# A change to a kernel

A Trainium2 kernel in Tile. Each change is traced through the code before it is run; then its result is given, and at the end why.

## The inputs

From the reference program:

~~~python
D_MODEL = 1024
BATCH = 1
SEQ = 256
DEPTH = 2
CHUNK = 64
Q_BLOCK = 128
PLE_DIM = 256
MLA_HEADS = 4
MLA_NOPE = 64
MLA_ROPE = 32
MLA_V = 64
MLA_Q_RANK = 192
MLA_KV_RANK = 128
ROPE_THETA = 10000.0
DIFF_HEADS = 4
DIFF_QK = 64
DIFF_V = 2 * DIFF_QK
SB_HEADS = 4
SB_D = 64
REL_BUCKETS = 32
REL_MAX_DIST = 128
N_EXPERTS = 16
N_GROUPS = 4
EXPERTS_PER_GROUP = N_EXPERTS // N_GROUPS
TOP_K = 2
D_EXPERT = 512
MLA_IN = MLA_Q_RANK + MLA_KV_RANK + MLA_ROPE
DIFF_IN = 2 * DIFF_HEADS * 2 * DIFF_QK + DIFF_HEADS * DIFF_V
SB_IN = 3 * SB_HEADS * SB_D
D_IN = MLA_IN + DIFF_IN + SB_IN
D_MIX = MLA_HEADS * MLA_V + DIFF_HEADS * DIFF_V + SB_HEADS * SB_D
DEEPNORM_ALPHA = (2 * DEPTH) ** 0.25
DEEPNORM_BETA = (8 * DEPTH) ** -0.25
EPS = 1e-5
NEG_INF = -1e30
GLA_HEADS = 4
GLA_DK = 128
GLA_DV = 128
GLA_QK = GLA_HEADS * GLA_DK
GLA_V = GLA_HEADS * GLA_DV
GLA_GATE_RANK = 16
GLA_GATE_NORM = 16.0
GLA_CHUNK = 64
GMLP_GROUPS = 4
GMLP_GROUP_CH = 128
GMLP_CHUNK = 128
MOBA_HEADS = 4
def setup_inputs(seed=0):
    out = dict(first_inputs(seed))
    for name, value in second_inputs(seed + 1).items():
        if name != "x":
            out[name + "_2"] = value
    return out
def setup_inputs(seed=0):
    import zlib
    import numpy as np
    out = dict(_drawn_inputs(seed))
    spreads = {}
    factors = {'mla_q_norm': 8.0,
     'mla_kv_norm': 4.767,
     'w_gate_up_2': 2.763,
     'b_gate_2': 7.772,
     'gla_norm_w_2': 27.333,
     'gmlp_ln_g_2': 51.629,
     'gmlp_ln_b_2': 48.596,
     'gmlp_b_s_2': 2.992}
    for name, (base, spread) in spreads.items():
        noise = np.random.default_rng([zlib.crc32(name.encode()), seed]).standard_normal(out[name].shape)
        drawn = base * np.exp(spread * noise) if base else spread * noise
        out[name] = __import__('jax').numpy.asarray(drawn.astype(out[name].dtype))
    for name, factor in factors.items():
        out[name] = (out[name] * factor).astype(out[name].dtype)
    return out
~~~

## The kernel

This version passes the check below. Parts that the changes do not touch are left out, as marked.

~~~python
import math
from contextlib import ExitStack
import numpy as np
import concourse.bass as bass
import concourse.tile as tile
from concourse import mybir
F32 = mybir.dt.float32
F32R = mybir.dt.float32r
BF16 = mybir.dt.bfloat16
I32 = mybir.dt.int32
AF = mybir.ActivationFunctionType
OP = mybir.AluOpType
# ... lines 13 to 15 left out
D = 1024
KD = 8
NE = 16
# ... lines 19 to 23 left out
O2 = dict(gq=0, gk=512, gv=1024, gg=1536, glr=2048, gu=2064, gvv=2576, mq=3088, mk=3600, mv=4112, gl=4624)
# ... lines 25 to 28 left out
def t5_thresholds():
    import jax
    import jax.numpy as jnp
# ... lines 32 to 37 left out
def level_order():
    tau = t5_thresholds()
    order, theta = [15], [-1e9]
    for j in range(14, -1, -1):
        order.append(j)
        theta.append(float(-tau[j] + 1))
    for j in range(1, 16):
        order.append(16 + j)
        theta.append(float(tau[j - 1]))
# ... lines 47 to 50 left out
def make_consts():
    cols = []
    def put(name, a):
        a = np.asarray(a, np.float32).reshape(128, -1)
        CONST_COLS[name] = (sum(c.shape[1] for c in cols), a.shape[1])
        cols.append(a)
# ... lines 57 to 75 left out
    half = np.arange(16, dtype=np.float32)
# ... lines 77 to 82 left out
    return np.ascontiguousarray(np.concatenate(cols, 1))
def tiled(w, cols):
    k = w.shape[0] // 128
    parts = [np.ascontiguousarray(w[:, a:b].reshape(k, 128, b - a).transpose(1, 0, 2)).reshape(-1) for a, b in cols]
    return np.concatenate(parts)
N2 = [(0, 512), (512, 1024)]
def prep(inp):
    g = {k: np.asarray(v) for k, v in inp.items()}
# ... lines 91 to 101 left out
    a["w_gate"] = np.concatenate([tiled(g["w_gate"][l, e], [(0, 512)]) for l in range(L) for e in range(NE)])
    a["w_up"] = np.concatenate([tiled(g["w_up"][l, e], [(0, 512)]) for l in range(L) for e in range(NE)])
    a["w_down"] = np.concatenate([tiled(g["w_down"][l, e], N2) for l in range(L) for e in range(NE)])
    a["ple_proj"] = np.concatenate([tiled(g["ple_proj"][l], N2) for l in range(L)])
    a["ple_gate"] = np.concatenate([tiled(g["ple_gate"][l], N2) for l in range(L)])
    a["w_in2"] = np.concatenate([tiled(g["w_in_2"][l], [(o, o + n) for _, o, n in W2_ORDER]) for l in range(L)])
# ... lines 108 to 114 left out
    a["rb"] = g["router_b"].reshape(1, 16)
    a["wgu"] = np.concatenate([g["w_gate_up_2"], g["b_gate_2"][:, None, :]], 1)
    a["wsT"] = g["gmlp_w_s_2"].transpose(0, 3, 1, 2)
    order, _ = level_order()
    rel = g["rel_bias"]
    a["lev"] = np.stack([rel[np.asarray(order)], rel[np.asarray([order[0]] + order[:-1])]])
    cols = []
    for l in range(L):
        qn = np.pad(g["mla_q_norm"][l], (0, 64)).reshape(2, 128).T
        cols += [qn, g["mla_kv_norm"][l][:, None], g["diff_subln"][l][:, None], g["gla_norm_w_2"][l][:, None],
                 g["gmlp_b_s_2"][l].T]
    a["pcol"] = np.concatenate(cols, 1)
    a["lnp"] = np.stack([np.stack([np.concatenate([g[f"ln{i}_{c}" + s][l] for c in "gb"]) for l in range(L) for i in (1, 2)])
                         for s in ("", "_2")]).reshape(8, 2048)
    a["gln"] = np.stack([np.concatenate([g["gmlp_ln_g_2"][l], g["gmlp_ln_b_2"][l]]) for l in range(L)])
    a["lam"] = np.stack([np.concatenate([g["diff_lambda_" + n][l] for n in ("q1", "k1", "q2", "k2")]) for l in range(L)])
    a["const"] = make_consts()
    return {k: np.ascontiguousarray(v) for k, v in a.items()}
PC = dict(qn=0, kvn=2, subln=3, gnw=4, bs=5)
PCW = 9
def bcast_rows(ap, n=128):
    return bass.AP(tensor=ap.tensor, offset=ap.offset, ap=[[0, n]] + [list(q) for q in ap.ap[1:]])
import bisect
def np_rearrange(m, pattern, **sizes):
    left, right = (s.strip() for s in pattern.split("->"))
    def groups(s):
        out, cur = [], None
        for tok in s.replace("(", " ( ").replace(")", " ) ").split():
            if tok == "(":
                cur = []
            elif tok == ")":
                out.append(cur)
                cur = None
            elif cur is not None:
# ... lines 149 to 152 left out
    gl, gr = groups(left), groups(right)
    size, full = dict(sizes), []
    for g, n in zip(gl, m.shape):
        known = 1
        free = None
# ... lines 158 to 162 left out
        if free is not None:
            size[free] = n // known
        full += [(a, size[a]) for a in g]
    names = [a for a, _ in full]
    v = m.reshape([n for _, n in full]).transpose([names.index(a) for g in gr for a in g])
    return v.reshape([int(np.prod([size[a] for a in g])) for g in gr])
_MIRROR = {}
SB, PS, DR = 0, 1, 2
class VT:
    count = 0
    def __init__(self, rec, pool, space, shape, dtype, name, tag, bufs, cls=None):
        self.cls = cls
        self.rec, self.pool, self.space, self.shape, self.dtype = rec, pool, space, tuple(shape), dtype
        self.name, self.tag, self.bufs, self.real = name, tag, bufs, None
        self.key = (id(pool), tag or name)
        self.left = 0
        self.free = 0.0
        self.acc = []
        rec.bufs[self.key] = bufs
        if self.shape not in _MIRROR:
            _MIRROR[self.shape] = np.arange(int(np.prod(shape)), dtype=np.int32).reshape(shape)
        self.width = int(np.prod(shape[1:]))
    def get(self):
        if self.real is None:
            kw = dict(tag=self.tag, bufs=self.bufs) if self.tag else {}
            self.real = self.pool.tile(list(self.shape), self.dtype, name=self.name, **kw)
        return self.real
class V:
    __slots__ = ("t", "m", "chain", "dtype")
    def __init__(self, t, m, chain, dtype):
        self.t, self.m, self.chain, self.dtype = t, m, chain, dtype
# ... lines 194 to 196 left out
    def __getitem__(self, k):
        return V(self.t, self.m[k], self.chain + (("i", k),), self.dtype)
    def rearrange(self, pat, **kw):
        return V(self.t, np_rearrange(self.m, pat, **kw), self.chain + (("r", (pat, kw)),), self.dtype)
    def to_broadcast(self, shape):
        return V(self.t, np.broadcast_to(self.m, shape), self.chain + (("b", shape),), self.dtype)
    def bitcast(self, dt):
        return V(self.t, self.m, self.chain + (("c", dt),), dt)
    def real(self):
        a = self.t.get()
        for k, v in self.chain:
# ... lines 208 to 211 left out
            elif k == "b":
                a = a.to_broadcast(list(v))
# ... lines 214 to 216 left out
    def region(self):
# ... lines 218 to 220 left out
        w = t.width
        z = (0,) * (self.m.ndim - 1)
        p0, p1 = int(self.m[(0,) + z]) // w, int(self.m[(-1,) + z]) // w + 1
        g = max(1, (w + 63) // 64)
        b = np.zeros(w // g + 1, np.uint8)
# ... lines 226 to 232 stand in the diff
        self.rec, self.name = rec, name
    def __getattr__(self, fn):
        return lambda *a, **k: self.rec.add(self.name, fn, a, k)
class Pool:
    def __init__(self, rec, real, space, bufs):
        self.rec, self.real, self.space, self.bufs = rec, real, space, bufs
    def tile(self, shape, dtype, name, tag=None, bufs=None, cls=None):
        t = VT(self.rec, self.real, self.space, shape, dtype, name, tag, bufs or self.bufs, cls)
        return V(t, _MIRROR[t.shape], (), dtype)
QUOTA = {"dense": 4}
ENGINES = ("tensor", "vector", "scalar", "gpsimd", "sync")
TICK = 10240 / 3
# ... lines 245 to 251 stand in the diff
        if self.sink is not None:
# ... lines 253 to 259 stand in the diff
        ins = [a for a in list(args[1:]) + [v for k, v in kw.items() if k not in ("out", "accum_out")] if isinstance(a, V)]
        outs = [a for a in outs if isinstance(a, V)]
# ... lines 262 to 268 stand in the diff
        for views, w in ((ins, False), (outs, True)):
            for v in views:
                t = v.t
                if t not in o.tiles:
                    o.tiles.append(t)
                r = v.region()
                for q, r2, w2 in t.acc:
                    if (w or w2) and q is not o and r[0] < r2[1] and r2[0] < r[1] and r[2] & r2[2]:
                        deps.add(q.i)
                if w:
                    t.acc = [x for x in t.acc if not (r[0] <= x[1][0] and x[1][1] <= r[1] and not (x[1][2] & ~r[2]))]
                t.acc.append((o, r, w))
        o.deps = deps
# ... lines 282 to 301 stand in the diff
        for o in ops:
            o.wait = len(o.deps)
            for d in o.deps:
                users[d].append(o)
        slots = {k: [0.0] * n for k, n in self.bufs.items()}
        count = {k: np.zeros(len(ops) + 1, np.int32) for k in self.bufs}
        last = {}
        for o in ops:
            for t in o.new:
                t.first = o.i
            for t in o.tiles:
# ... lines 313 to 345 stand in the diff
                    if t.cls and live.get(t.cls, 0) >= QUOTA[t.cls]:
                        return None
                    if count[t.key][front:t.first].max() >= self.bufs[t.key]:
                        return None
                f = slots[t.key]
# ... lines 351 to 366 stand in the diff
                if best is None or c < best[1] - slack:
                    best = (o, c, s)
                if c <= now + 1:
                    break
            return best
        while len(seq) < len(ops):
            best = None
            for e, lst in ready.items():
                if not lst:
                    continue
                if e not in best_of:
                    best_of[e] = pick(e)
                c = best_of[e]
                if c is not None and (best is None or c[1] < best[1]):
                    best = c
            if best is None:
                stuck = [(o.i, o.eng, o.fn, o.src, [(t.name, t.tag, len(slots[t.key])) for t in o.new]) for l in ready.values() for o in l][:20]
                raise RuntimeError(f"no order found at {len(seq)} of {len(ops)}: {stuck}")
# ... lines 385 to 391 stand in the diff
                    if t.cls:
                        live[t.cls] = live.get(t.cls, 0) + 1
                    if t.first > front:
                        count[t.key][front:t.first] += 1
                    best_of.clear()
            dur = o.dur
            if o.eng == "tensor":
                tick = int(s / TICK)
                if cols.get(tick - 1, 0.0) < 3060:
                    dur = 2 * o.dur
                cols[tick] = cols.get(tick, 0.0) + o.cols
            elif o.table and table not in o.table:
# ... lines 404 to 412 stand in the diff
            if o.nbytes:
                dma = max(dma, end + 1200.0) + o.nbytes / 345.0
                end = dma + 900.0
            o.end, o.s = end, s
            seq.append(o)
            done[o.i] = True
            if o.i == front:
                front += int(np.argmin(done[front:]))
                best_of.clear()
            for t in o.tiles:
                t.left -= 1
                t.free = max(t.free, end)
                if not t.left:
                    bisect.insort(slots[t.key], t.free + 60.0)
                    if t.cls:
                        live[t.cls] -= 1
                    best_of.clear()
            for u in users[o.i]:
                if o.nbytes:
                    r = end + 100.0
                elif u.eng != o.eng:
                    r = end + o.lat
                elif o.eng in ("vector", "scalar", "gpsimd"):
                    r = end + 130.0
                else:
                    r = end
                rtime[u.i] = max(rtime[u.i], r)
# ... lines 440 to 452 stand in the diff
        x = self.call(o.eng, o.fn, o.args, o.kw)
        DUMP.append((x.ins.name if hasattr(x, 'ins') else str(x), o.s, o.dur, o.eng, o.fn, o.i, o.src))
    def call(self, eng, fn, args, kw):
        r = lambda a: a.real() if isinstance(a, V) else a
        return getattr(getattr(self.tc.nc, eng), fn)(*[r(a) for a in args], **{k: r(v) for k, v in kw.items()})
    def run(self):
        import time
        t0 = time.time()
        seq = self.order()
        print('order', time.time() - t0, len(seq), self.span)
        with self.tc.manual_schedule():
            for o in seq:
                if o.fn == "if":
                    n = self.tc.nc.values_load(o.args[0].real(), min_val=0, max_val=S)
                    with self.tc.If(n > o.args[1]):
                        for c in o.body:
                            self.call(*c)
                else:
                    self.issue(o)
SLACK = {"vector": 150.0, "scalar": 150.0}
def cost(o, ins, outs):
    o.nbytes, o.cols, o.table = 0, 0.0, ()
    size = lambda v: v.m.size // v.m.shape[0]
    n = size(outs[0]) if outs else 1
    psum = any(v.t.space == PS for v in ins + outs)
    if o.fn == "dma_start":
        o.nbytes = (outs[0] if outs else ins[0]).m.size * 4
        return {"sync": 450.0, "scalar": 60.0}.get(o.eng, 1000.0), 0.0
    if o.eng == "tensor":
        if o.fn == "transpose":
            k = ins[0].shape[0]
            o.cols = 4.0 * k if False else 2.0 * k
            return 109.0 if k > 64 else 80.0, 200.0
        lhsT = o.args[1]
        m, rows = lhsT.shape[1], lhsT.shape[0] / 128
        if lhsT.dtype == F32R:
            d = max(0.4222 * n, 107.0 if m > 64 else 54.0)
        elif lhsT.dtype == BF16:
# ... lines 491 to 493 left out
        o.cols = d * 2.4 * rows
        return d, 200.0
    if o.eng == "scalar":
        if o.fn == "activation":
            o.table = TABLES.get(o.args[2].name if len(o.args) > 2 else o.kw["func"].name, ())
        d = 0.84 * n + (75.0 if psum else 95.0)
        return d + (93.0 if "accum_out" in o.kw else 0.0), 210.0
    if o.eng == "vector":
        two = o.fn in ("tensor_tensor", "tensor_add", "tensor_sub", "tensor_mul", "scalar_tensor_tensor", "bn_stats", "tensor_reduce",
                       "reciprocal")
        if o.fn in ("tensor_reduce", "bn_stats", "bn_aggr"):
            n = size(ins[0])
        if o.fn == "reciprocal":
# ... lines 507 to 510 left out
def trace_src():
    import sys
    f, out = sys._getframe(3), []
    while f is not None and len(out) < 3 and f.f_code.co_name != "build":
# ... lines 515 to 517 left out
class XT:
    def __init__(self, hi, lo):
        self.hi, self.lo = hi, lo
class HV:
    def __init__(self, f, k):
        self.f, self.k = f, k
    def __getitem__(self, key):
        _, h, n = key
        return self.f[h // 2].rearrange("p (h n) -> p h n", n=256)[0:self.k, h % 2, n]
class Model:
    def __init__(self, tc, A, ctx):
        self.nc, self.A = Recorder(tc), A
        def pool(n, kind=SB, **k):
            return Pool(self.nc, ctx.enter_context(tc.tile_pool(name=n, bufs=1, **k)), kind, 1)
        self.cp = pool("const")
        self.ring = pool("ring")
# ... lines 534 to 539 left out
    def nm(self, s):
        self.n += 1
        return f"{s}_{self.n}"
    def ps(self, name="ps", cls=None):
        return self.pp.tile([128, 512], F32, name=self.nm(name), tag="ps", bufs=8, cls=cls)
    def t2k(self, name, dt=F32, bufs=21):
        return self.work.tile([128, 512], dt, name=self.nm(name), tag="t2k", bufs=bufs)
    def sm(self, cols, name="sm", dt=F32):
        assert cols <= 64
        if cols > 16:
            return self.small.tile([128, cols], dt, name=self.nm(name), tag="sm64", bufs=6)
        return self.small.tile([128, cols], dt, name=self.nm(name), tag="sm", bufs=40)
    def x4(self, name, shape=(128, 4, 256)):
        return self.acts.tile(list(shape), F32R, name=self.nm(name), tag="x4", bufs=12)
    def xT(self, name, nt=2):
        return XT([self.x4(name) for _ in range(nt)], [self.x4(name) for _ in range(nt)])
    def htile(self, name):
        return self.acts.tile([128, 2, 1024], F32, name=self.nm(name), tag="h", bufs=2)
    def wblock(self, ap, off, kt, nb):
        nc = self.nc
        out = []
        step = min(kt, 1024 // nb)
        for c in range(0, kt, step):
            kk = min(step, kt - c)
            raw = self.ring.tile([128, 1024], F32, name=self.nm("raw"), tag="raw", bufs=5)
            hi = self.ring.tile([128, 1024], F32R, name=self.nm("whi"), tag="whi", bufs=6)
            lo = self.ring.tile([128, 1024], F32R, name=self.nm("wlo"), tag="wlo", bufs=6)
            w = kk * nb
            nc.sync.dma_start(raw[:, :w], bass.AP(tensor=ap.tensor, offset=ap.offset + off + c * nb,
                                                  ap=[[kt * nb, 128], [1, w]]))
            nc.scalar.copy(hi[:, :w], raw[:, :w])
            nc.vector.tensor_sub(lo[:, :w], raw[:, :w], hi[:, :w])
            out.append((hi[:, :w].rearrange("p (k n) -> p k n", n=nb), lo[:, :w].rearrange("p (k n) -> p k n", n=nb), c, kk))
        return out
    def mm_ops(self, x, w):
        ops = []
        for hi, lo, c, kk in w:
            for j in range(kk):
                k = c + j
                ops += [(x.hi[k // 4][:, k % 4], hi[:, j]), (x.lo[k // 4][:, k % 4], hi[:, j])]
            for j in range(kk):
                k = c + j
                ops += [(x.hi[k // 4][:, k % 4], lo[:, j])]
        return ops
    def mm_tok(self, ps, x, w, t, nb, start=True, stop=True):
        ops = self.mm_ops(x, w)
        for i, (xx, ww) in enumerate(ops):
            self.nc.tensor.matmul(ps[:, :nb], xx[:, t * 128:(t + 1) * 128], ww[:, :nb],
                                  start=start and i == 0, stop=stop and i == len(ops) - 1)
    def mm_feat(self, out, x, w, c0, m):
        ops = self.mm_ops(x, w)
        for i, (xx, ww) in enumerate(ops):
            self.nc.tensor.matmul(out, ww[:, c0:c0 + m], xx, start=(i == 0), stop=(i == len(ops) - 1))
    def split_ps(self, hi, lo, ps, scale=None):
        nc = self.nc
        if scale is None:
            nc.scalar.copy(hi, ps)
            nc.vector.tensor_sub(lo, ps, hi)
# ... lines 598 to 624 stand in the diff
        return t
    def layernorm(self, acc, resid, lnp, hnew, x, t, alpha=ALPHA):
        nc = self.nc
        tt = [self.t2k("lnt") for _ in range(2)]
        st = self.sm(12, "st")
        for n in range(2):
            sl = slice(n * 512, n * 512 + 512)
            nc.vector.scalar_tensor_tensor(tt[n], resid[:, t, sl], alpha, acc[n], op0=OP.mult, op1=OP.add)
            nc.vector.bn_stats(st[:, n * 6:n * 6 + 6], tt[n])
        mv = self.sm(2, "mv")
        nc.vector.bn_aggr(mv, st.rearrange("p (a b) -> p a b", b=6))
        rs = self.rsqrt(mv[:, 1:2], 1e-5, 1)
        for n in range(2):
# ... lines 638 to 640 left out
            nc.vector.scalar_tensor_tensor(hnew[:, t, sl], tt[n], rs, lnp[:, 1024 + n * 512:1536 + n * 512],
                                           op0=OP.mult, op1=OP.add)
            if x is not None:
                self.feat(hnew[:, t, sl], x, n, t)
    def setup(self):
        nc, A = self.nc, self.A
# ... lines 647 to 649 left out
        self.c = {k: ct[:, o:o + n] for k, (o, n) in CONST_COLS.items()}
# ... lines 651 to 663 left out
        pos = self.cp.tile([128, 2, 2], I32, name="pos")
# ... lines 665 to 672 left out
        ki = self.sm(64, "ki", I32)
# ... lines 674 to 676 left out
        c1 = float(np.float32(6.28125))
        rest = 2 * math.pi - c1
        c2 = float((np.array([rest], np.float32).view(np.uint32) & np.uint32(0xFFFFF000)).view(np.float32)[0])
        c3 = float(np.float32(rest - c2))
        r = ang
        for cc in (c1, c2, c3):
            r2 = self.sm(64, "rr")
            nc.vector.scalar_tensor_tensor(r2, kf, -cc, r, op0=OP.mult, op1=OP.add)
            r = r2
        PI, TP, LIM = math.pi, 2 * math.pi, 3.1415925
        def wrap(v):
            for cmp, sgn, lim in ((OP.is_gt, -TP, PI), (OP.is_lt, TP, -PI)):
# ... lines 689 to 698 left out
        nc.vector.tensor_scalar(rc, r, PI / 2, None, op0=OP.add)
# ... lines 700 to 707 left out
    def load_x(self):
        nc, A = self.nc, self.A
        x = self.xT("x")
        for i in range(2):
            raw = self.ring.tile([128, 4, 256], F32, name=self.nm("raw"), tag="raw", bufs=5)
            nc.sync.dma_start(raw, A["xT"][:, 4 * i:4 * i + 4])
            nc.scalar.copy(x.hi[i], raw)
            nc.vector.tensor_sub(x.lo[i], raw, x.hi[i])
# ... lines 716 to 718 left out
    def rope(self, dst, src, kind, t, heads):
# ... lines 720 to 722 left out
        s4 = src.rearrange("p h (a b) -> p h a b", a=2)
        a = self.work.tile([128, heads, 2, 16], F32, name=self.nm("ropa"), tag="rop", bufs=6)
        b = self.work.tile([128, heads, 2, 16], F32, name=self.nm("ropb"), tag="rop", bufs=6)
# ... lines 726 to 729 left out
    def attn(self, q, k, scale, mask):
# ... lines 731 to 743 left out
        mx, sm, nm = self.sm(8, "mx"), self.sm(8, "sum"), self.sm(8, "nm")
# ... lines 745 to 747 left out
        nc.vector.tensor_scalar(nm, mx, -scale, None, op0=OP.mult)
# ... lines 749 to 777 left out
        ps = self.ps("pT")
# ... lines 779 to 788 left out
    def feat(self, src, x, n, t, scale=None):
# ... lines 790 to 795 left out
    def setup1(self):
        nc, A = self.nc, self.A
# ... lines 798 to 847 left out
        self.rb = self.cp.tile([128, 16], F32, name="rb")
# ... lines 849 to 863 left out
    def mixers1(self, l, x):
        nc, A = self.nc, self.A
# ... lines 866 to 954 left out
        mx, sm = self.sm(16, "dmx"), self.sm(16, "dsm")
        nm = self.sm(16, "dnm")
# ... lines 957 to 1007 left out
        for t in range(2):
# ... lines 1009 to 1030 left out
            for i in range(2):
                pv = pt.rearrange("p (a b) -> p a b", b=128)[:, 2 * i:2 * i + 2]
                ks = slice(2, 4) if i == 0 else slice(0, 2)
                self.split_ps(mixT.hi[i][:, ks, tsl], mixT.lo[i][:, ks, tsl], pv, sl1)
        w = wb(3)
        sq_, sk_ = self.t2k("sbq"), self.t2k("sbk")
        for i, (a, sc) in enumerate(((sq_, 0.125), (sk_, 1.0))):
# ... lines 1038 to 1051 left out
        for par in range(2):
# ... lines 1053 to 1057 left out
            for j in range(2):
                o = zA[par][:, j * 256:(j + 1) * 256]
                b = zB[par][:, j * 128:(j + 1) * 128]
                kk, qq = sk_[r, j * 256:(j + 1) * 256], sq_[r, j * 256:(j + 1) * 256]
                nc.tensor.matmul(o, kk[:, 0:128], qq, start=False, stop=True, skip_group_check=True)
                nc.tensor.matmul(b, kk[:, 128:256], qq[:, 128:256], start=False, stop=True, skip_group_check=True)
        zs = [(zB[0], 256), (zB[1], 256), (zA[0], 512), (zA[1], 512)]
        sp = []
        for z, n in zs:
# ... lines 1067 to 1071 left out
            nc.vector.scalar_tensor_tensor(e, z, 0.0, e, op0=OP.max, op1=OP.add)
# ... lines 1073 to 1087 left out
        self.split_ps(mixT.hi[1][:, 2:4], mixT.lo[1][:, 2:4], p.rearrange("p (a b) -> p a b", b=256))
        return mixT
    def wo_ln(self, l, h, mixT, keep_tok=True):
        nc, A = self.nc, self.A
        lnp = self.load_lnp(2 * l)
        ww = [self.wblock(A["w_o"], l * D * D + n * D * 512, 8, 512) for n in range(2)]
        hn = self.htile("h1")
        x1 = self.xT("x1")
        acc = {}
        for n in range(2):
            for t in range(2):
                acc[n, t] = self.ps("wo", "dense")
                self.mm_tok(acc[n, t], mixT, ww[n], t, 512)
        for t in range(2):
            self.layernorm([acc[0, t], acc[1, t]], h, lnp, hn, x1, t)
        return hn, x1
    def route(self, x):
        nc = self.nc
        lg = self.sm(32, "lg")
        for t in range(2):
            p = self.ps("router")
            ts = slice(t * 128, t * 128 + 128)
            for k in range(8):
                nc.tensor.matmul(p[:, 0:32], x.hi[k // 4][:, k % 4, ts], self.rw[:, k, :], start=k == 0, stop=True,
                                 skip_group_check=True)
                nc.tensor.matmul(p[:, 0:16], x.lo[k // 4][:, k % 4, ts], self.rw[:, k, 0:16], start=False, stop=True,
# ... lines 1114 to 1118 left out
        nc.vector.tensor_scalar(sc, sc, 0.5, 0.5, op0=OP.mult, op1=OP.add)
        sel = self.sm(32, "sel")
        nc.vector.tensor_tensor(sel.rearrange("p (t e) -> p t e", e=16), sc.rearrange("p (t e) -> p t e", e=16),
                                self.rb[:, None, :].to_broadcast([128, 2, 16]), op=OP.add)
# ... lines 1123 to 1135 left out
        nc.vector.scalar_tensor_tensor(s2, f1, -1e9, sel, op0=OP.mult, op1=OP.add)
# ... lines 1137 to 1147 left out
        gate, den = self.sm(32, "gate"), self.sm(2, "den")
        nc.vector.tensor_mul(gate, sc, pick)
        g3 = gate.rearrange("p (t e) -> p t e", e=16)
        nc.vector.tensor_reduce(den, g3, axis=AX.X, op=OP.add)
# ... lines 1152 to 1156 left out
        nc.tensor.matmul(p[:, 16:32], self.c["sut"], pick[:, 16:32], start=False, stop=True)
        nc.tensor.matmul(p[:, 32:48], self.c["ones"], pick[:, 0:16], start=True, stop=False)
        nc.tensor.matmul(p[:, 32:48], self.c["ones"], pick[:, 16:32], start=False, stop=True)
        slot = self.sm(32, "slot")
        nc.vector.scalar_tensor_tensor(slot, p[:, 0:32], 1.0, pick, op0=OP.add, op1=OP.mult)
        most = self.small.tile([128, 1], I32, name=self.nm("most"), tag="most", bufs=2)
        nc.vector.tensor_reduce(most, p[:, 32:48], axis=AX.X, op=OP.max)
        return gate, slot, most
    def moe_rest(self, l, x, gate, slot, r, cap):
        nc, A = self.nc, self.A
        gr = self.sm(32, "grest")
        nc.vector.scalar_tensor_tensor(gr, slot, float(cap), gate, op0=OP.is_gt, op1=OP.mult)
        for e in range(NE):
            wg = self.wblock(A["w_gate"], (l * NE + e) * D * 512, 8, 512)
            sg = []
            for t in range(2):
                p = self.ps("rg", "dense")
                self.mm_tok(p, x, wg, t, 512)
                a = self.t2k("rg")
                nc.scalar.activation(a, p, AF.Silu)
                sg.append(a)
            wu = self.wblock(A["w_up"], (l * NE + e) * D * 512, 8, 512)
            hT = []
            for t in range(2):
                hT.append(XT(*([self.t2k("rh", F32R).rearrange("p (k t) -> p k t", t=128)] for _ in range(2))))
                p = self.ps("ru", "dense")
                self.mm_tok(p, x, wu, t, 512)
                nc.vector.scalar_tensor_tensor(sg[t], p, gr[:, t * 16 + e:t * 16 + e + 1], sg[t], op0=OP.mult, op1=OP.mult)
                self.feat(sg[t], hT[t], 0, 0)
            for n in range(2):
                wd = self.wblock(A["w_down"], ((l * NE + e) * 2 + n) * 512 * 512, 4, 512)
                for t in range(2):
                    p = self.ps("ry", "dense")
                    self.mm_tok(p, hT[t], wd, 0, 512)
                    sl = slice(n * 512, n * 512 + 512)
                    nc.vector.scalar_tensor_tensor(r[:, t, sl], p, 2.0, r[:, t, sl], op0=OP.mult, op1=OP.add)
    def ple(self, l, x, r):
        nc, A = self.nc, self.A
        ph, pl = (self.t2k(n, F32R).rearrange("p (k t) -> p k t", k=2) for n in ("pTh", "pTl"))
        raw = self.ring.tile([128, 2, 256], F32, name=self.nm("raw"), tag="raw", bufs=5)
        nc.sync.dma_start(raw, A["pT"][l])
        nc.scalar.copy(ph, raw)
        nc.vector.tensor_sub(pl, raw, ph)
        px = XT([ph], [pl])
        for n in range(2):
            w = self.wblock(A["ple_gate"], l * D * D + n * D * 512, 8, 512)
# ... lines 1203 to 1209 left out
            w = self.wblock(A["ple_proj"], l * 256 * D + n * 256 * 512, 2, 512)
            for t in range(2):
                p = self.ps("pp", "dense")
                self.mm_tok(p, px, w, t, 512)
                nc.vector.scalar_tensor_tensor(th[t], th[t], 1.0, p, op0=OP.add, op1=OP.mult)
                sl = slice(n * 512, n * 512 + 512)
                nc.vector.tensor_add(r[:, t, sl], r[:, t, sl], th[t])
    def moe(self, l, h, x, cap=CAP):
        nc, A = self.nc, self.A
        ht = XT([self.x4("hth", (128, 1024)) for _ in range(2)], [self.x4("htl", (128, 1024)) for _ in range(2)])
        for t in range(2):
            nc.scalar.copy(ht.hi[t], h[:, t])
            nc.vector.tensor_sub(ht.lo[t], h[:, t], ht.hi[t])
        gate, slot, most = self.route(x)
# ... lines 1224 to 1230 stand in the diff
        nc.vector.tensor_copy(g2[:, :, 0], gate)
        nc.vector.tensor_sub(g2[:, :, 1], gate, g2[:, :, 0])
        XG, OH = {}, {}
        def onehot(g):
            OH[g] = [self.t2k("oh", F32R).rearrange("p (e s) -> p e s", s=128) for _ in range(2)]
            for t in range(2):
                s = slot[:, t * 16 + g * 4:t * 16 + g * 4 + 4, None].to_broadcast([128, 4, 128])
                nc.vector.tensor_tensor(OH[g][t], s, self.c["iota"][:, None, :].to_broadcast([128, 4, 128]), op=OP.is_equal)
        def gather(g):
            onehot(g)
            XG[g] = [self.x4("xg", (128, 2, 4, 128)) for _ in range(4)]
            for k in range(8):
                p = self.ps("xg")
                for i, src in enumerate((ht.hi, ht.lo)):
                    for t in range(2):
                        nc.tensor.matmul(p[:, i * 256:(i + 1) * 256], src[t][:, k * 128:(k + 1) * 128],
                                         OH[g][t][:, :, 0:64], start=t == 0, stop=t == 1)
                o = XG[g][k // 2][:, k % 2].rearrange("p e (i s) -> p i e s", i=2)
                i = p.rearrange("p (i e s) -> p i e s", i=2, e=4)
                if k % 2:
                    nc.scalar.copy(o, i)
                else:
                    nc.vector.tensor_copy(o, i)
# ... lines 1254 to 1259 stand in the diff
            xg = XG[e // 4]
            p = self.ps("st")
            for t in range(2):
                nc.tensor.transpose(p[:, t * 128:(t + 1) * 128], OH[e // 4][t][:, e % 4].bitcast(F32), self.ident)
            for t in range(2):
                nc.tensor.matmul(p[:, 256:258], OH[e // 4][t][:, e % 4], g2[:, t * 16 + e, :], start=t == 0, stop=t == 1)
            st = self.t2k("st", F32R)[:, 0:256]
            nc.scalar.copy(st, p[:, 0:256])
            gw = self.sm(1, "gw")
            nc.vector.tensor_reduce(gw, p[:, 256:258], axis=AX.X, op=OP.add)
            gu = []
            for i, name in enumerate(("w_gate", "w_up")):
                w = self.wblock(A[name], (l * NE + e) * D * 512, 8, 512)
                p = self.ps("gu", "dense")
                ops = [(c + j, part[:, j]) for hi, lo, c, kk in w for part in (hi, lo) for j in range(kk)]
                for q, (k, ww) in enumerate(ops):
                    nc.tensor.matmul(p, xg[k // 2][:, k % 2, e % 4, :], ww, start=q == 0, stop=q == len(ops) - 1)
# ... lines 1277 to 1286 left out
                                     start=True, stop=True)
            sg, hid = self.t2k("sg")[:, 0:256], self.t2k("hid")[:, 0:256]
            nc.scalar.activation(sg, p[:, 0:256], AF.Silu)
            nc.vector.tensor_mul(hid, sg, p[:, 256:512])
            hT = self.t2k("hT", F32R).rearrange("p (f i s) -> p f i s", i=2, s=64)
# ... lines 1292 to 1312 stand in the diff
        hn, x1 = self.wo_ln(l, h, mixT)
        r, acc = self.moe(l, hn, x1, cap)
        lnp = self.load_lnp(2 * l + 1)
        h2 = self.htile("h2")
        x2 = self.xT("x2")
        for t in range(2):
            self.layernorm([acc[0, t], acc[1, t]], r, lnp, h2, x2, t, alpha=0.5)
        return h2, x2
    def block2(self, l, h, x, last):
        nc, A = self.nc, self.A
        off = l * D * 7696
        wat = {}
        for name, _, n in W2_ORDER:
            wat[name] = (off, n)
            off += D * n
        def wb(name):
            o, n = wat[name]
            return self.wblock(A["w_in2"], o, 8, n)
        pc = self.pcol[:, l * PCW:(l + 1) * PCW]
        gln = [self.t2k("gln") for _ in range(2)]
# ... lines 1333 to 1342 left out
        for t in range(2):
# ... lines 1344 to 1347 left out
            st = self.sm(6)
            nc.vector.bn_stats(st, v)
            mv = self.sm(2)
            nc.vector.bn_aggr(mv, st)
            rs = self.rsqrt(mv[:, 1:2], 1e-5, 1)
            nc.vector.scalar_tensor_tensor(v, v, mv[:, 0:1], gln[0], op0=OP.subtract, op1=OP.mult)
            nc.vector.scalar_tensor_tensor(v, v, rs, gln[1], op0=OP.mult, op1=OP.add)
# ... lines 1355 to 1364 left out
        for t in range(2):
# ... lines 1366 to 1369 left out
            for g in range(4):
                sl = slice(g * 128, g * 128 + 128)
                nc.vector.scalar_tensor_tensor(u[t][:, sl], p[:, sl], pc[:, PC["bs"] + g:PC["bs"] + g + 1], u[t][:, sl],
                                               op0=OP.add, op1=OP.mult)
            self.feat(u[t], bT, 0, t)
        w = wb("glr")
        lr = self.work.tile([17, 256], F32, name=self.nm("lr"), tag="lr", bufs=1)
# ... lines 1377 to 1438 left out
        at = []
        for t in range(2):
            p = self.ps("at")
# ... lines 1442 to 1457 left out
        st = []
# ... lines 1459 to 1569 left out
        acc = {}
        ww = [self.wblock(A["w_out"], l * D * D + n * D * 512, 8, 512) for n in range(2)]
# ... lines 1572 to 1580 left out
        acc = {(n, t): self.ps("ff") for n in range(2) for t in range(2)}
# ... lines 1582 to 1636 left out
~~~

## The check

Each version is built for the chip and then run in the instruction-level simulator with its race detector on. The run must end, and the outputs must be finite and agree with the reference within bounds. A version can fail by a data race, a semaphore race, a deadlock, NaN or inf, wrong values, a read of memory that it has not written, or a refusal by the build. The simulator fills memory that was never written with NaN and refuses most reads of bytes that still belong to an earlier tile. Tile gives a tile its slot at its first write; tiles of one tag take their slots in the order in which the code first writes them, while other ready work may be reordered; a deadlock over slots is found when the kernel is built.

## Change 1, to the kernel above

~~~diff
--- before.py
+++ after.py
@@ -226,7 +226,7 @@
         b[(self.m[0] % w) // g] = 1
         return p0, p1, int.from_bytes(np.packbits(b).tobytes(), "little")
 class Op:
-    __slots__ = ("i", "eng", "fn", "args", "kw", "dur", "lat", "deps", "users", "new", "tiles", "epoch", "wait", "prio", "table", "cols", "body",
+    __slots__ = ("i", "eng", "fn", "args", "kw", "dur", "lat", "deps", "users", "new", "tiles", "epoch", "room", "wait", "prio", "table", "cols", "body",
                  "nbytes", "end", "s", "src")
 class Engine:
     def __init__(self, rec, name):
@@ -245,7 +245,7 @@
 TABLES = {"Exp": ("exp", "ln"), "Tanh": ("exp",), "Ln": ("ln",), "Silu": ("silu",), "Gelu": ("gelu",), "Sin": ("sin",)}
 class Recorder:
     def __init__(self, tc):
-        self.tc, self.ops, self.bufs, self.epoch, self.prio, self.sink = tc, [], {}, 0, 0, None
+        self.tc, self.ops, self.bufs, self.sink = tc, [], {}, None
         self.tensor, self.vector, self.scalar, self.gpsimd, self.sync = (
             Engine(self, n) for n in ("tensor", "vector", "scalar", "gpsimd", "sync"))
     def add(self, eng, fn, args, kw):
@@ -253,7 +253,7 @@
             self.sink.append((eng, fn, args, kw))
             return
         o = Op()
-        o.i, o.eng, o.fn, o.args, o.kw, o.epoch, o.body = len(self.ops), eng, fn, args, kw, self.epoch, None
+        o.i, o.eng, o.fn, o.args, o.kw, o.room, o.body = len(self.ops), eng, fn, args, kw, (), None
         outs = [args[0]] if "out" not in kw else [kw["out"]]
         if kw.get("accum_out") is not None:
             outs.append(kw["accum_out"])
@@ -262,7 +262,7 @@
         self.link(o, ins, outs)
         o.dur, o.lat = cost(o, ins, outs)
         o.src = trace_src()
-        o.prio = o.i + self.prio
+        o.prio = o.i
         self.ops.append(o)
     def link(self, o, ins, outs):
         deps, o.tiles = set(), []
@@ -282,20 +282,22 @@
         o.new = [t for t in o.tiles if not t.left]
         for t in o.tiles:
             t.left += 1
-    def branch(self, value, limit, body):
+    def branch(self, value, limit, body, room):
         o = Op()
-        o.i, o.eng, o.fn, o.args, o.kw, o.epoch = len(self.ops), "all", "if", (value, limit), {}, self.epoch + 1
+        o.i, o.eng, o.fn, o.args, o.kw, o.src = len(self.ops), "branch", "if", (value, limit), {}, "branch"
         self.sink = []
         body()
         o.body, self.sink = self.sink, None
+        own = lambda x: isinstance(x, V) and not x.t.left
+        keys = {x.t.tag: x.t.key for _, _, a, k in o.body for x in list(a) + list(k.values()) if own(x)}
         ins = [value]
         for _, _, a, k in o.body:
             ins += [x for x in list(a) + list(k.values()) if isinstance(x, V) and x.t.left]
         outs = [x for _, _, a, k in o.body for x in a[:1] if isinstance(x, V) and x.t.left]
+        o.room = [(keys[tag], n) for tag, n in room.items()]
         self.link(o, ins, outs)
-        o.dur, o.lat, o.prio, o.nbytes, o.cols, o.table = 600.0, 0.0, o.i, 0, 0.0, ()
+        o.dur, o.lat, o.prio, o.nbytes, o.cols, o.table = 200.0, 0.0, o.i, 0, 0.0, ()
         self.ops.append(o)
-        self.epoch += 2
     def order(self):
         ops = self.ops
         users = [[] for _ in ops]
@@ -313,33 +315,28 @@
                 last[t] = o.i
         for t, e in last.items():
             count[t.key][t.first:e + 1] += 1
+        for o in ops:
+            for k, n in o.room:
+                count[k][o.i] += n
         done = np.zeros(len(ops) + 1, bool)
         front = 0
         held = set()
         live = {}
-        left_epoch = {}
-        for o in ops:
-            left_epoch[o.epoch] = left_epoch.get(o.epoch, 0) + 1
         clock = {e: 0.0 for e in ENGINES}
         dma, table, cols = 0.0, None, {}
-        ready = {e: [] for e in ENGINES + ("all",)}
-        epoch = min(left_epoch)
-        later = {}
+        ready = {e: [] for e in ENGINES + ("branch",)}
         rtime = [0.0] * len(ops)
         seq = []
         best_of = {}
         def push(o):
-            if o.epoch > epoch:
-                later.setdefault(o.epoch, []).append(o)
-            else:
-                bisect.insort(ready[o.eng], o, key=lambda o: o.prio)
-                best_of.pop(o.eng, None)
+            bisect.insort(ready[o.eng], o, key=lambda o: o.prio)
+            best_of.pop(o.eng, None)
         for o in ops:
             if not o.wait:
                 push(o)
         def slot_time(o):
             s = 0.0
-            for t in o.new:
+            for t in o.tiles:
                 if t in held:
                     continue
                 if t.first > front:
@@ -351,16 +348,20 @@
                 if not f:
                     return None
                 s = max(s, f[0])
+            for k, n in o.room:
+                if len(slots[k]) < n:
+                    return None
+                s = max(s, slots[k][n - 1])
             return s
         def pick(e):
             now = clock.get(e, 0.0)
             slack = SLACK.get(e, 0.0)
             best = None
             for o in ready[e][:80]:
-                s = slot_time(o) if o.new else 0.0
+                s = slot_time(o)
                 if s is None:
                     continue
-                s = max(s, rtime[o.i], max(clock.values()) if e == "all" else now)
+                s = max(s, rtime[o.i], now)
                 c = s
                 if e == "scalar" and o.table and table not in o.table:
                     c += 1500.0
@@ -385,7 +386,7 @@
             o, _, s = best
             ready[o.eng].remove(o)
             best_of.pop(o.eng, None)
-            for t in o.new:
+            for t in o.tiles:
                 if t not in held:
                     slots[t.key].pop(0)
                     held.add(t)
@@ -404,9 +405,9 @@
                 dur += 1283.0
                 table = o.table[0]
             end = s + dur
-            if o.eng == "all":
+            if o.eng == "branch":
                 for e in clock:
-                    clock[e] = end
+                    clock[e] = max(clock[e], s) + o.dur
                 best_of.clear()
             else:
                 clock[o.eng] = end
@@ -440,13 +441,6 @@
                 u.wait -= 1
                 if not u.wait:
                     push(u)
-            left_epoch[o.epoch] -= 1
-            while epoch in left_epoch and not left_epoch[epoch]:
-                del left_epoch[epoch]
-                if left_epoch:
-                    epoch = min(left_epoch)
-                    for u in later.pop(epoch, []):
-                        push(u)
         self.span = max(o.end for o in seq)
         return seq
     def issue(self, o):
@@ -598,27 +592,25 @@
         else:
             nc.scalar.activation(hi, ps, AF.Copy if not isinstance(scale, V) else AF.Identity, scale=scale)
             nc.vector.scalar_tensor_tensor(lo, ps, scale, hi, op0=OP.mult, op1=OP.subtract)
-    def rsqrt(self, v, eps, n, mul=None):
+    def rsqrt(self, v, eps, n, mul=1.0):
         nc = self.nc
         x = self.sm(n, "rx")
-        if mul is None:
-            nc.vector.tensor_scalar(x, v, eps, None, op0=OP.add)
-        else:
-            nc.vector.tensor_scalar(x, v, mul, eps, op0=OP.mult, op1=OP.add)
+        nc.vector.tensor_scalar(x, v, mul * 2.0 ** 26, eps * 2.0 ** 26, op0=OP.mult, op1=OP.add)
         i = self.sm(n, "ri", I32)
         nc.vector.tensor_scalar(i, x.bitcast(I32), 1, None, op0=OP.logical_shift_right)
-        y = self.sm(n, "ry")
-        nc.vector.tensor_scalar(y.bitcast(I32), i, -1.0, float(0x5f3759df), op0=OP.mult, op1=OP.add)
-        for _ in range(3):
+        z = self.sm(n, "rz")
+        nc.vector.tensor_scalar(z.bitcast(I32), i, -1.0, float(0x5f3759df - 2 ** 31), op0=OP.mult, op1=OP.add)
+        for k in (3.0, 12.0, 768.0):
             a = self.sm(n, "ra")
-            nc.vector.tensor_mul(a, y, y)
-            b = self.sm(n, "rb")
-            nc.vector.tensor_mul(b, a, x)
-            nc.vector.tensor_scalar(b, b, -0.5, 1.5, op0=OP.mult, op1=OP.add)
-            y2 = self.sm(n, "ry")
-            nc.vector.tensor_mul(y2, y, b)
-            y = y2
-        return y
+            if n == 1:
+                nc.vector.scalar_tensor_tensor(a, z, x, z, op0=OP.mult, op1=OP.mult)
+            else:
+                nc.vector.tensor_mul(a, z, z)
+                nc.vector.tensor_mul(a, a, x)
+            z2 = self.sm(n, "rz")
+            nc.vector.scalar_tensor_tensor(z2, a, -k, z, op0=OP.add, op1=OP.mult)
+            z = z2
+        return z
     def load_lnp(self, row):
         t = self.acts.tile([128, 2048], F32, name=self.nm("lnp"), tag="lnp", bufs=1)
         self.nc.scalar.dma_start(t, bcast_rows(self.A["lnp"][row:row + 1]))
@@ -1224,7 +1216,8 @@
         r = self.htile("r")
         for t in range(2):
             nc.scalar.activation(r[:, t], h[:, t], AF.Copy, scale=2.0 * ALPHA)
-        nc.branch(most[0:1, 0:1], cap, lambda: self.moe_rest(l, x, gate, slot, r, cap))
+        nc.branch(most[0:1, 0:1], cap, lambda: self.moe_rest(l, x, gate, slot, r, cap),
+                  dict(raw=5, whi=6, wlo=6, t2k=10, ps=4, sm64=1))
         if cap < CAP:
             nc.vector.scalar_tensor_tensor(slot, slot, float(cap), slot, op0=OP.is_le, op1=OP.mult)
         g2 = self.small.tile([128, 32, 2], F32R, name=self.nm("g2"), tag="g2", bufs=1)
@@ -1254,6 +1247,23 @@
         gather(0)
         self.ple(l, x, r)
         acc = {(n, t): self.ps("acc") for n in range(2) for t in range(2)}
+        def down(e, st, hT):
+            ys = []
+            for n in range(2):
+                w = self.wblock(A["w_down"], ((l * NE + e) * 2 + n) * 512 * 512, 4, 512)
+                p = self.ps("y")
+                ops = [(c + j, part[:, j]) for hi, lo, c, kk in w for part in (hi, lo) for j in range(kk)]
+                for q, (k, ww) in enumerate(ops):
+                    nc.tensor.matmul(p, hT[:, k].rearrange("p i s -> p (i s)"), ww, start=q == 0, stop=q == len(ops) - 1)
+                yh, yl = self.t2k("yh", F32R), self.t2k("yl", F32R)
+                self.split_ps(yh, yl, p)
+                ys.append((yh, yl))
+            for t in range(2):
+                for n in range(2):
+                    for q in range(2):
+                        nc.tensor.matmul(acc[n, t], st[:, t * 128:(t + 1) * 128], ys[n][q], start=e == 0 and q == 0,
+                                         stop=e == NE - 1 and q == 1)
+        pend = []
         for e in range(NE):
             if e % 4 == 2 and e < 14:
                 gather(e // 4 + 1)
@@ -1292,21 +1302,10 @@
             h3 = hid.rearrange("p (f s) -> p f s", s=64)
             nc.scalar.copy(hT[:, :, 0], h3)
             nc.vector.tensor_sub(hT[:, :, 1], h3, hT[:, :, 0])
-            ys = []
-            for n in range(2):
-                w = self.wblock(A["w_down"], ((l * NE + e) * 2 + n) * 512 * 512, 4, 512)
-                p = self.ps("y")
-                ops = [(c + j, part[:, j]) for hi, lo, c, kk in w for part in (hi, lo) for j in range(kk)]
-                for q, (k, ww) in enumerate(ops):
-                    nc.tensor.matmul(p, hT[:, k].rearrange("p i s -> p (i s)"), ww, start=q == 0, stop=q == len(ops) - 1)
-                yh, yl = self.t2k("yh", F32R), self.t2k("yl", F32R)
-                self.split_ps(yh, yl, p)
-                ys.append((yh, yl))
-            for t in range(2):
-                for n in range(2):
-                    for q in range(2):
-                        nc.tensor.matmul(acc[n, t], st[:, t * 128:(t + 1) * 128], ys[n][q], start=e == 0 and q == 0,
-                                         stop=e == NE - 1 and q == 1)
+            pend.append((e, st, hT))
+            if e:
+                down(*pend.pop(0))
+        down(*pend.pop(0))
         return r, acc
     def block1(self, l, h, x, cap=CAP):
         mixT = self.mixers1(l, x)
~~~

### Trace

1. Hunks in order.
 - `Op.__slots__` gains `room` and keeps `epoch`.
 - `Recorder.__init__` drops `epoch` and `prio`; `add` sets `o.room = ()` and `o.prio = o.i`.
 - `branch` gets a `room` argument, its own engine name "branch", and a list of (key, count) pairs.
 - `order` drops epochs, adds room to `count`, and checks room in `slot_time`. Slots are now taken for any unheld tile in `o.tiles`, not only `o.new`.
 - The branch's clock rule changes.
 - `rsqrt` is rewritten with tiles rx, ri, rz, ra (tag sm, 40 slots).
 - The `moe` call passes `raw=5, whi=6, wlo=6, t2k=10, ps=4, sm64=1`.
 - The down-projection becomes `down(e, st, hT)`, run one expert late through `pend`.

2. Names. Is any removed field still read? The printed `order` no longer uses `left_epoch`, `epoch` or `later`; `o.epoch` is neither set nor read. The branch op sets `src`, `body`, `room`, `dur`, `lat`, `prio`, `nbytes`, `cols` and `table`, and `link` sets `deps`, `tiles` and `new`. The common path reads `o.dur`, `o.table` and `o.nbytes`, all set. Whether a left-out line reads `nc.prio` is not visible.

3. Branch dependences. With the epochs gone, can an op cross the If wrongly? `ins` takes `value` and every body operand with `x.t.left`, so `most`, `x`, `gate`, `slot`, `r` and the identity are linked. `outs` takes `a[:1]`, and the body's outer write is `nc.vector.scalar_tensor_tensor(r[:, t, sl], ...)`, a first argument. Where `cap < CAP`, the later `scalar_tensor_tensor(slot, slot, float(cap), ...)` therefore waits by WAR on the branch. `ple`'s `tensor_add(r...)` waits by WAW, and the initial `activation(r[:, t], ...)` precedes it by RAW. Body-only tiles are not seen by outside ops. Crossing ops touch other tiles, or only read what the body only reads too.

4. Room keys. `keys[tag]` needs each tag among the body's own tiles. `wblock` gives raw, whi and wlo; "rg" and "rh" give t2k; `self.ps` gives ps; `gr = self.sm(32, ...)` has more than 16 columns, so sm64. Every key exists.

5. Is room enough for the body, which Tile will allocate inside the If?
 - `wblock(…, 8, 512)` has step 2, so 4 chunks: 4 raw, 4 whi, 4 wlo. The next block starts after the previous block's matmuls in program order. Six slots cover that: two free, then two released ones.
 - t2k per expert: 2 rg, then 2 rh for each t, making at most 6 live, below 10.
 - ps: one p at a time plus the transposes in `feat`, whose lines are left out apart from its signature; 4 are reserved.
 - sm64: only gr.
 The reservation covers what is visible.

6. Can the list scheduler get stuck on the room? At the branch's position, raw, whi and wlo have no crossing tile: each `wo_ln` block is consumed before `moe`. sm64 has `gate` and `slot` crossing, plus 1, against 6. No t2k from `layernorm` crosses. Program-order count at the branch is thus within each limit.
 An early tile must pass `count[t.key][front:t.first].max() >= self.bufs[t.key]`, and that range now includes the branch's added n, so early tiles cannot eat the reservation. When `front` reaches the branch, all earlier ops are done and `len(slots[k]) < n` is false. `slots[k][n-1]` is then a valid index.

7. `for t in o.tiles` in place of `o.new`. Take the two `bn_stats` writes to `st[:, 0:6]` and `st[:, 6:12]`: disjoint regions, so no dependence, and the second may be picked first. Under the new rule it takes the slot itself, and `held` stops a second pop. `t.first` stays the program-order index, so the count test still speaks of the right range. A read has a dependence on its writer, so an unheld tile is normally an output. Two unheld outputs of one key would pop twice, but printed ops have one output, and `accum_out` goes to a small tile. `best_of.clear()` follows every pop, so no stale choice remains.

8. Clock. For "branch", `clock.get(e, 0.0)` is 0, and `ready` has that key. After it, each engine's clock is `max(clock[e], s) + o.dur`. These numbers only affect ordering; semaphores come from Tile. The real order is one linear issue sequence whose slots are free in that sequence, and the If is issued as one unit with `values_load` before it.

9. `rsqrt` algebra. Let x = 2^26(v·mul + eps). The constant 0x5f3759df − 2^31 is about −5.5e8; subtracting i flips the sign bit of the old guess, so z = −y. For x = 1, i = 0x1fc00000, and the sum is about −1.08e9, inside int32. The largest i, about 1.07e9, gives −1.62e9, still inside. The Trainium skill's VectorE page says compute is fp32 and integers are exact only below 2^24, so rounding of about 128 in the bits appears: a relative 1e-5 in a seed that is already off by 3%, which is harmless.
 - k = 3: (xy² − 3)(−y) = 2y1.
 - k = 12: a = 4xy1², (a − 12)·2y1 = −8y1(3 − xy1²) = −16y2.
 - k = 768: a = 256xy2², (a − 768)(−16y2) = 4096·y2(3 − xy2²) = 8192y3.
 y3 is 1/(2^13·sqrt(v·mul + eps)), so the return is 1/sqrt(v·mul + eps), positive. Three steps take 3.4% to below fp32 rounding.

10. `rsqrt` operands. For n = 1, `scalar_tensor_tensor(a, z, x, z)` uses x as a [128,1] fp32 scalar, legal on VectorE by its page on scalar operands, and x is recorded as an input through `args[1:]`. For n > 1 two `tensor_mul`s do it. Nine small tiles replace twelve. Each z2 is written before the next trip reads it. The default `mul=1.0` serves `self.rsqrt(mv[:, 1:2], 1e-5, 1)`; other callers' `mul` is in left-out lines.

11. Pipelined experts. e = 0: pend = [0], no `down`. e = 1: append 1, `down(0)`. e = 8: `down(7)`. e = 15: `down(14)`, then after the loop `down(15)`. Each expert is run once. `start=e == 0 and q == 0` uses the parameter e, so each acc bank starts once, at expert 0; `stop` falls at expert 15, q = 1, last. WAW on acc keeps that order.
 The tuple binds `st` and `hT` of the right expert, and nothing overwrites those tiles while later ops still count in `t.left`.

12. Lifetimes under the delay. t2k in program order at the end of trip e: OH 2 to 4, st 2, hT 2, sg and hid, yh and yl 4, plus left-out gate/up temporaries: about 14 visible, against 21. x4: ht 4, XG 4, and x's 4 freed after `ple`, so `gather(1)` fits in 12; `down` does not read XG. PSUM: acc 4, then one or two of st, gu or y at a time, out of 8. w_down takes 2 chunks of whi after gu's 4 are consumed.

13. Weighing. No printed line gives a fault. The riskiest access is the If body's tiles sharing slots with work now moved across it; `if len(slots[k]) < n: return None` with the room in `count` closes that. The sign and scale chain of `rsqrt` closes with 8192·2^-13 = 1. What remains is Tile's handling of an If with tiles open across it, and the left-out callers. The forecast is a pass.

Verdict before the run: it passes the check (chance of passing: 80 in 100).

### Result

The version deadlocked.

~~~text
DeadlockException: Deadlock detected!
Tile rg_420_1979 (needed by I-1952, BassTileConditionalBlock from kernel.py::461) is waiting for a slot of tag 'ps' of pool 'psum' (bufs=8); only 3 of that tag's slots are held (by S0_2307_1769, S0_4616_149, S1_2308_1773), but this control-flow block can't start until as many are free as its body uses.
If the tiles on a line above must be live at the same time, raise bufs= for their tag or give some of them another tag.
  line 1632, in kernel: with tile.TileContext(nc) as tc:
~~~

## Trying a fix

The message says that the If cannot start although only 3 of 8 'ps' slots are held, by S0_2307, S0_4616 and S1_2308, so 5 free slots are too few. The change passes `ps=4`, and `slot_time` accepts those 5. Its room appears sized by tiles live at once, but "as many are free as its body uses" points to the tiles the body takes. One expert in `moe_rest` takes 2 rg, 2 ru and 4 ry from 'ps', already 8, and 16 experts take far more. The count therefore reaches bufs=8. The old epochs kept later tiles out. `t2k=10` has the same slip: 6 tiles per expert, 96 in all, against 21 slots. Both reservations must cover their whole tag, as raw, whi and wlo already do. Changing them at the call keeps independent work movable.

~~~diff
--- before.py
+++ after.py
@@ -1218,5 +1218,5 @@
             nc.scalar.activation(r[:, t], h[:, t], AF.Copy, scale=2.0 * ALPHA)
         nc.branch(most[0:1, 0:1], cap, lambda: self.moe_rest(l, x, gate, slot, r, cap),
-                  dict(raw=5, whi=6, wlo=6, t2k=10, ps=4, sm64=1))
+                  dict(raw=5, whi=6, wlo=6, t2k=21, ps=8, sm64=1))
         if cap < CAP:
             nc.vector.scalar_tensor_tensor(slot, slot, float(cap), slot, op0=OP.is_le, op1=OP.mult)
~~~

With 8 and 21 in `count` at the branch, no later 'ps' or t2k tile can be opened across it, and the branch itself waits until both tags are wholly free. The risk is a tile that crosses in program order, which could end in "no order found"; the printed router, layernorm and mixer tiles are consumed before it. A tag used only in left-out lines of `feat`, or another fault hidden by this one, remains possible. A pass is likely. Chance of passing: 84 in 100.

The patched version passed the check.

The run confirms that reservations of 8 `ps` and 21 `t2k` slots together pass; the patched version was not run on a chip. The patch cures the fault. In exchange, no `ps` or `t2k` tile first written after the If in the code can take its slot ahead of the If, even one that would be released in time; other work may still cross. The build named only `ps`, so whether `t2k=21` was needed is untested. The message shows that 5 free `ps` slots are too few but does not print the number demanded; 6 and 7 were not tried. The try took partly from left-out lines that no `ps` or `t2k` tile crosses the If in program order. The pass fits this but does not prove it: such a tile could have kept the branch from finding the whole tag free.

## Why change 1 failed

The deciding rule is in the message: where its body uses none of a tag's live tiles, as with `ps` here, a control-flow block starts only when its whole demand on that tag is free. The recorder placed the If by a smaller number, in `if len(slots[k]) < n:`, and tiles hoisted from beyond it could keep the difference. Before the change `if o.epoch > epoch:` held later ops back, so no tile first written after the branch could occupy a slot there.

On a chip. The build stops while the instructions are being ordered, so no program exists and nothing reaches a chip.

The trace in hindsight. Step 5 went wrong: "one p at a time plus the transposes in `feat`... 4 are reserved". It counted peak live tiles, assuming that the block asks for no more than that peak, and never asked what it needs before it starts. The 8 visible `self.ps` calls per expert, set beside `bufs=8`, were the sign to check.

Step 6 found that early tiles "cannot eat the reservation", which is true only of the amount reserved; it did not ask how many of the other slots hoisted tiles could hold. The removal of `left_epoch` and `later` opened that way. Step 8's "slots are free in that sequence" and step 13's claim that the room test "closes that" rest on the same assumption. The test itself was sound: the patched version keeps it and changes only two numbers.

The `rsqrt` algebra of step 9, the tile counts of step 10 and the `pend` order of step 11 recount correctly.

To carry over. When a barrier around a Tile If is removed, compare the slots left free by tiles that can now be live across it with what Tile demands for the whole body before it starts, not with the body's rotating peak.
